# A change to a kernel

A Trainium2 kernel in Tile for eight cores. Each change is traced through the code before it is run; then its result is given, and at the end why.

## The inputs

From the reference program:

~~~python
D_MODEL = 1024
BATCH = 1
SEQ = 2048
DEPTH = 1
D_MIX = D_MODEL
SB_HEADS = 8
SB_HEAD_DIM = 64
SB_WIDTH = SB_HEADS * SB_HEAD_DIM
DF_HEADS = 4
DF_HEAD_DIM = 64
DF_V_DIM = 2 * DF_HEAD_DIM
DF_QK_WIDTH = DF_HEADS * 2 * DF_HEAD_DIM
DF_WIDTH = DF_HEADS * DF_V_DIM
IN_COLS = 4 * SB_WIDTH + 2 * DF_QK_WIDTH + 2 * DF_WIDTH
BLOCK_Q = 128
EPS = 1e-6
kernel_name = "hybrid_stickbreak_diffattn_adaln_block"
_drawn_inputs = setup_float32
def setup_float32(seed: int = 0) -> dict:
    key = jax.random.key(0)
    ks = jax.random.split(key, 16)
    f32 = jnp.float32
    d = D_MODEL
    return {
        "x": jax.random.normal(ks[0], (BATCH, SEQ, d), f32),
        "c": jax.random.normal(ks[1], (BATCH, d), f32),
        "norm_g": 1.0 + 0.02 * jax.random.normal(ks[2], (DEPTH, d), f32),
        "w_ada": 0.5 * d ** -0.5 * jax.random.normal(ks[3], (DEPTH, d, 3 * d), f32),
        "b_ada": 0.01 * jax.random.normal(ks[4], (DEPTH, 3 * d), f32),
        "w_in": d ** -0.5 * jax.random.normal(ks[5], (DEPTH, d, IN_COLS), f32),
        "q_norm_g": 1.0 + 0.02 * jax.random.normal(ks[6], (DEPTH, DF_HEAD_DIM), f32),
        "k_norm_g": 1.0 + 0.02 * jax.random.normal(ks[7], (DEPTH, DF_HEAD_DIM), f32),
        "lambda_q1": 0.1 * jax.random.normal(ks[8], (DEPTH, DF_HEAD_DIM), f32),
        "lambda_k1": 0.1 * jax.random.normal(ks[9], (DEPTH, DF_HEAD_DIM), f32),
        "lambda_q2": 0.1 * jax.random.normal(ks[10], (DEPTH, DF_HEAD_DIM), f32),
        "lambda_k2": 0.1 * jax.random.normal(ks[11], (DEPTH, DF_HEAD_DIM), f32),
        "subln_g": 1.0 + 0.02 * jax.random.normal(ks[12], (DEPTH, DF_V_DIM), f32),
        "w_out": D_MIX ** -0.5 * jax.random.normal(ks[13], (DEPTH, D_MIX, d), f32),
    }
def setup_float32(seed=0):
    import zlib
    import numpy as np
    out = dict(_drawn_inputs(seed))
    spreads = {}
    factors = {'norm_g': 6.337,
     'b_ada': 6.082,
     'q_norm_g': 8.0,
     'k_norm_g': 8.0,
     'lambda_q1': 5.718,
     'lambda_k1': 64.0,
     'lambda_q2': 64.0,
     'subln_g': 36.298,
     'lambda_k2': 8.0}
    for name, (base, spread) in spreads.items():
        noise = np.random.default_rng([zlib.crc32(name.encode()), seed]).standard_normal(out[name].shape)
        drawn = base * np.exp(spread * noise) if base else spread * noise
        out[name] = __import__('jax').numpy.asarray(drawn.astype(out[name].dtype))
    for name, factor in factors.items():
        out[name] = (out[name] * factor).astype(out[name].dtype)
    return out
def setup_inputs():
    return {k: jnp.asarray(v).astype(jnp.bfloat16) for k, v in setup_float32(0).items()}
~~~

## The kernel

This version passes the check below.

~~~python
import math
import ml_dtypes
import numpy as np
import concourse.bass as bass
from concourse import mybir
from concourse.libnrt import TRN2_NUM_CORES_PER_NODE, PhysicalAddress, get_dma_mask_from_physical, logical_to_physical_core_id
AF = mybir.ActivationFunctionType
OP = mybir.AluOpType
AX = mybir.AxisListType
BF = mybir.dt.bfloat16
FH = mybir.dt.float16
F32 = mybir.dt.float32
ALL = ("core_a", "core_b", "hbm")
GROUPS = [list(range(8))]
NEG = -1.0e30
EPS = 1e-6
LAM_INIT = 0.8 - 0.6 * math.exp(0.0)
NW = 576
C_SQ, C_SK, C_DQ, C_DK, C_SV, C_SG, C_DG, C_DV = 0, 64, 128, 192, 256, 320, 384, 448
def input_shard_spec():
    return {"w_ada": (None, None, ALL), "b_ada": (None, ALL)}
def _tables():
    i = np.arange(128)
    r, c = i[:, None], i[None, :]
    ident = (r == c).astype(np.float32)
    m_ge = np.where(r >= c, NEG, 0.0)
    m_gt = np.where(r > c, NEG, 0.0)
    m_lt = np.where(c > r, NEG, 0.0)
    bft = np.stack([ident, m_ge, m_gt, m_lt, -m_ge], 1).astype(ml_dtypes.bfloat16)
    tri = (r >= c).astype(np.float32)
    dmat = (r == c - 1).astype(np.float32) - ident
    edge = ((r == 127) & (c == 0)).astype(np.float32)
    shift = (r == c - 1).astype(np.float32)
    ones = np.ones((128, 128), np.float32)
    fht = np.stack([ident, tri, 0.5 * dmat, 0.5 * edge, 0.5 * shift, ones], 1).astype(np.float16)
    s = np.arange(2048)
    slope = np.stack([(2.0 ** (-2.0 * (core // 2 + 1))) * s for core in range(8)]).astype(np.float16)
    parity = np.array([[1.0 - core % 2, core % 2] for core in range(8)], np.float32)
    return bft, fht, slope, parity
def kernel(tc, ins, outs):
    nc = tc.nc
    out = outs[0]
    x, w_in, w_out, w_ada = ins["x"], ins["w_in"], ins["w_out"], ins["w_ada"]
    bft_np, fht_np, slope_np, par_np = _tables()
    bft_d = nc.inline_tensor(bft_np, name="tab_bf")
    fht_d = nc.inline_tensor(fht_np, name="tab_fh")
    slope_d = nc.inline_tensor(slope_np, name="tab_slope")
    par_d = nc.inline_tensor(par_np, name="tab_par")
    mm = nc.tensor.matmul
    ET = mybir.EngineType
    with (
        tc.sbuf_pool(name="const", bufs=1) as cp,
        tc.sbuf_pool(name="work", bufs=2) as wp,
        tc.sbuf_pool(name="work4", bufs=4) as wp4,
        tc.sbuf_pool(name="works", bufs=10) as wps,
        tc.psum_pool(name="big", bufs=6) as pb,
        tc.psum_pool(name="acc", bufs=1) as pa,
        tc.manual_schedule(engines={ET.Activation, ET.PE, ET.DVE, ET.Pool}),
    ):
        pid = nc.sync.partition_id()
        pid2, pidm = pid // 2, pid % 2
        def big(dtype=F32, shape=(128, 512)):
            return pb.tile(list(shape), dtype, tag="big", name="big")
        pre = tc.sbuf_pool(name="pre", bufs=1)
        pp = pre.__enter__()
        bft = cp.tile([128, 5, 128], BF, name="bft")
        fht = cp.tile([128, 6, 128], FH, name="fht")
        xo = pp.tile([128, 2, 1024], BF, name="xo")
        wa = pp.tile([128, 8, 384], BF, name="wa")
        W = pp.tile([128, 8, NW], BF, name="W")
        cT = cp.tile([128, 8], BF, name="cT")
        ba = cp.tile([128, 3], BF, name="ba")
        ng = cp.tile([128, 8], BF, name="ng")
        w3 = w_in[0, :, :].rearrange("(k p) c -> p k c", p=128)
        def load_x(h, eng, p):
            for c in (2 * h, 2 * h + 1):
                eng.dma_start(out=xo[(c % 2) * 64 : (c % 2) * 64 + 64, h, :], in_=x[0, bass.ds(p * 64 + c * 512, 64), :])
        load_x(0, nc.sync, pid)
        nc.sync.dma_start(out=wa[:], in_=w_ada[0, :, :].rearrange("(k p) c -> p k c", p=128))
        nc.scalar.dma_start(out=cT[:], in_=ins["c"][0, :].rearrange("(k p) -> p k", p=128), allow_slow_non_contiguous=True)
        nc.scalar.dma_start(out=ba[:], in_=ins["b_ada"][0, :].rearrange("(k p) -> p k", p=128), allow_slow_non_contiguous=True)
        nc.scalar.dma_start(out=fht[:, 0, :], in_=fht_d[:, 0, :])
        for c0, src in ((C_SQ, 0), (C_SK, 512), (C_DQ, 2048), (C_DK, 2560)):
            nc.sync.dma_start(out=W[:, :, c0 : c0 + 64], in_=w3[:, :, bass.ds(pid * 64 + src, 64)])
        nc.sync.dma_start(out=ng[:], in_=ins["norm_g"][0, :].rearrange("(k p) -> p k", p=128), allow_slow_non_contiguous=True)
        apid = nc.scalar.partition_id()
        apid2, apidm = apid // 2, apid % 2
        def second_loads():
            load_x(1, nc.scalar, apid)
            for c0, width, src in ((C_SV, 64, apid * 64 + 1024), (C_SG, 64, apid * 64 + 1536), (C_DV, 128, apid2 * 128 + 3072), (C_DG, 64, apid * 64 + 3584)):
                nc.scalar.dma_start(out=W[:, :, c0 : c0 + width], in_=w3[:, :, bass.ds(src, width)])
            nc.scalar.dma_start(out=fht[:, 1:6, :], in_=fht_d[:, 1:6, :])
            nc.scalar.dma_start(out=bft[:], in_=bft_d[:])
        QA = cp.tile([128, 2048], FH, name="QA")
        KA = cp.tile([128, 2048], FH, name="KA")
        qT = cp.tile([128, 2048], FH, name="qT")
        kT = cp.tile([128, 2048], FH, name="kT")
        phalf = cp.tile([128, 8], F32, name="phalf")
        nc.vector.memset(phalf[:], -0.5)
        warm = cp.tile([128, 1], F32, name="warm")
        nc.scalar.activation(warm[:], phalf[:, 0:1], AF.Square)
        gq = cp.tile([64, 2], BF, name="gq")
        nc.sync.dma_start(out=gq[:, 0:1], in_=ins["q_norm_g"][0, :].unsqueeze(1))
        nc.sync.dma_start(out=gq[:, 1:2], in_=ins["k_norm_g"][0, :].unsqueeze(1))
        lamv = cp.tile([128, 4, 64], BF, name="lamv")
        for i, n in enumerate(("lambda_q1", "lambda_k1", "lambda_q2", "lambda_k2")):
            nc.sync.dma_start(out=lamv[:, i, :], in_=ins[n][0:1, :].broadcast_to([128, 64]))
        for t in (KA, QA, qT, kT):
            nc.vector.memset(t[64:128, :], 0.0)
        nc.gpsimd.memset(KA[96:97, :], 1.0)
        nc.gpsimd.memset(QA[64:65, :], 1.0)
        Y = cp.tile([128, 16, 584], FH, name="Y")
        nc.vector.memset(Y[:, :, NW : NW + 8], 1.0)
        onf = cp.tile([128, 128], F32, name="onf")
        nc.vector.memset(onf[:], 1.0)
        nc.sync.dma_start(out=KA[64:65, :], in_=slope_d[bass.ds(pid, 1), :])
        subg = cp.tile([128, 64], BF, name="subg")
        nc.sync.dma_start(out=subg[:], in_=ins["subln_g"][0:1, bass.ds(pidm * 64, 64)].broadcast_to([128, 64]))
        par = cp.tile([128, 2], F32, name="par")
        nc.sync.dma_start(out=par[:], in_=par_d[bass.ds(pid, 1), :].broadcast_to([128, 2]))
        ident, m_ge, m_gt, m_lt, p_ge = (bft[:, i, :] for i in range(5))
        identh, tri, dmat, edge, shift, ones = (fht[:, i, :] for i in range(6))
        small = cp.tile([128, 3], F32, name="small")
        pm = big()
        for j in range(3):
            for k in range(8):
                mm(pm[:, j : j + 1], wa[:, k, j * 128 : (j + 1) * 128], cT[:, k : k + 1], start=k == 0, stop=k == 7)
        ss = cp.tile([128, 2], F32, name="ss")
        rr = cp.tile([128, 2], F32, name="rr")
        xs = pp.tile([128, 2, 1024], FH, name="xs")
        xTo = pp.tile([128, 4, 8, 64], FH, name="xTo")
        xT = [cp.tile([128, 8, 8, 64], FH, name=f"xT{c}") for c in range(4)]
        alls = cp.tile([128, 8, 3], F32, name="alls")
        def prep(h):
            sq = pp.tile([128, 1024], BF, name=f"sqx{h}")
            nc.scalar.activation(sq[:], xo[:, h, :], AF.Square, accum_out=ss[:, h : h + 1])
            nc.vector.tensor_scalar(ss[:, h : h + 1], ss[:, h : h + 1], 1.0 / 1024, EPS, OP.mult, OP.add)
            nc.gpsimd.tensor_tensor(rr[:, h : h + 1], ss[:, h : h + 1], phalf[:, 0:1], OP.pow)
            nc.vector.tensor_scalar_mul(xs[:, h, :], xo[:, h, :], rr[:, h : h + 1])
        def prep_t(h):
            tp = big(FH, (128, 8, 128))
            for k in range(8):
                nc.tensor.transpose(tp[:, k, :], xs[:, h, k * 128 : (k + 1) * 128], identh)
            tv = tp[:].rearrange("p k (t s) -> p t k s", t=2)
            nc.vector.tensor_copy(xTo[:, 2 * h, :, :], tv[:, 0, :, :])
            nc.scalar.copy(xTo[:, 2 * h + 1, :, :], tv[:, 1, :, :])
        nc.vector.tensor_tensor(small[:], pm[:, 0:3], ba[:], OP.add)
        prep(0)
        prep_t(0)
        mod = cp.tile([128, 24], F32, name="mod")
        A = cp.tile([128, 8], F32, name="A")
        shb = pp.tile([128, 8, 128], FH, name="shb")
        Wp = cp.tile([128, 8, NW], FH, name="Wp")
        bias = cp.tile([128, NW], F32, name="bias")
        accn = [0]
        def acc_bank():
            accn[0] += 1
            return pa.tile([128, 512], F32, name="accA" if accn[0] % 2 else "accB")
        QK, VG = (0, 256), (256, NW)
        def proj(b, part, fill=()):
            a, e = part
            c, i = b // 4, b % 4
            ps = acc_bank()
            fill = list(fill)
            for k in range(8):
                lt = xT[c][:, k, 2 * i : 2 * i + 2, :].rearrange("p r s -> p (r s)")
                mm(ps[:, 0 : e - a], lt, Wp[:, k, a:e], start=k == 0, stop=k == 7)
                if k % 2 and fill:
                    fill.pop(0)()
            nc.vector.tensor_tensor(Y[:, b, a:e], ps[:, 0 : e - a], bias[:, a:e], OP.add)
            for u in fill:
                u()
        def fold(part, groups):
            a, e = part
            pbias = big()
            for c0, width in groups:
                for k in range(8):
                    mm(pbias[:, c0 - a : c0 - a + width], shb[:, k, :], W[:, k, c0 : c0 + width], start=k == 0, stop=k == 7)
            for k in range(8):
                nc.vector.tensor_scalar_mul(Wp[:, k, a:e], W[:, k, a:e], A[:, k : k + 1])
            (nc.vector.tensor_copy if part == QK else nc.scalar.copy)(bias[:, a:e], pbias[:, 0 : e - a])
        ns, yns = {}, {}
        gqk = cp.tile([64, 1], F32, name="gqk")
        def norms_a(c, hf):
            yq = Y[:, 4 * c + 2 * hf : 4 * c + 2 * hf + 2, C_DQ : C_DQ + 128]
            if hf == 0:
                ns[c] = wp.tile([128, 8], F32, name="s2n")
            sq = wp.tile([128, 2, 128], F32, name="sqn")
            nc.vector.tensor_tensor(sq[:], yq, yq, OP.mult)
            s1 = wp.tile([128, 4], F32, name="s1n")
            nc.vector.tensor_reduce(s1[:], sq[:].rearrange("p b (j d) -> p (b j) d", j=2), AX.X, OP.add)
            nc.vector.tensor_scalar(s1[:], s1[:], 1.0 / 64, EPS, OP.mult, OP.add)
            nc.gpsimd.tensor_tensor(ns[c][:, 4 * hf : 4 * hf + 4], s1[:], phalf[:, 0:4], OP.pow)
        def norms_b(c):
            bs = slice(4 * c, 4 * c + 4)
            yn = yns[c] = wp.tile([128, 4, 2, 64], FH, name="yn")
            nc.vector.tensor_tensor(
                yn[:], Y[:, bs, C_DQ : C_DQ + 128].rearrange("p b (j d) -> p b j d", j=2),
                ns[c][:].rearrange("p (b j) -> p b j", j=2).unsqueeze(3).broadcast_to([128, 4, 2, 64]), OP.mult,
            )
        def transposes(c):
            q0 = c * 512
            yn = yns[c]
            tp = big(FH, (128, 8, 128))
            for i in range(4):
                nc.tensor.transpose(tp[:, 4 + i, :], Y[:, 4 * c + i, C_SQ : C_SQ + 128], identh)
            for i in range(4):
                nc.tensor.transpose(tp[:, i, :], yn[:, i, :, :].rearrange("p j d -> p (j d)"), identh)
            tpf = tp[:].rearrange("p a s -> p (a s)")
            nc.scalar.mul(qT[0:64, q0 : q0 + 512], tpf[0:64, 512:1024], 0.125)
            nc.scalar.copy(kT[0:64, q0 : q0 + 512], tpf[64:128, 512:1024])
            nc.vector.tensor_scalar_mul(QA[0:64, q0 : q0 + 512], tpf[0:64, 0:512], gqk[:])
            nc.vector.tensor_copy(KA[0:64, q0 : q0 + 512], tpf[64:128, 0:512])
        with tc.collective(replica_groups=GROUPS, shared_outs=[alls[:]] + [t[:] for t in xT], sems=5) as cc:
            def gather(c):
                cc.remote_dma_broadcast_einops(xT[c][:], xTo[:, c, :, :], remote_sem=cc.sems[c], repeat="R p k s -> S p k R s")
            cc.remote_dma_broadcast_einops(alls[:], small[:], remote_sem=cc.sems[4], repeat="R p f -> S p R f")
            gather(0)
            cc.wait_inc(cc.sems[4], 16, acquire=[alls[:]])
            gather(1)
            second_loads()
            nc.vector.tensor_copy(mod[:].rearrange("p (r j) -> p r j", j=3), alls[:])
            nc.vector.tensor_scalar_add(A[:], mod[:, 8:16], 1.0)
            nc.vector.tensor_tensor(A[:], A[:], ng[:], OP.mult)
            nc.vector.tensor_copy(shb[:], mod[:, 0:8].unsqueeze(2).broadcast_to([128, 8, 128]))
            fold(QK, ((C_SQ, 64), (C_SK, 64), (C_DQ, 64), (C_DK, 64)))
            cc.wait_inc(cc.sems[0], 16, acquire=[xT[0][:]])
            cc.wait_inc(cc.sems[1], 16, acquire=[xT[1][:]])
            proj(0, QK)
            proj(1, QK)
            norms_a(0, 0)
            proj(2, QK)
            prep(1)
            proj(3, QK)
            norms_a(0, 1)
            proj(4, QK)
            proj(5, QK)
            fold(VG, ((C_SV, 64), (C_SG, 64), (C_DV, 128), (C_DG, 64)))
            norms_b(0)
            prep_t(1)
            gather(2)
            gather(3)
            norms_a(1, 0)
            nc.vector.scalar_tensor_tensor(gqk[:], gq[:, 0:1], 0.125, gq[:, 1:2], OP.mult, OP.mult)
            proj(6, QK)
            transposes(0)
            proj(7, QK)
            norms_a(1, 1)
            cc.wait_inc(cc.sems[2], 16, acquire=[xT[2][:]])
            cc.wait_inc(cc.sems[3], 16, acquire=[xT[3][:]])
        lp = cp.tile([128, 2, 64], F32, name="lp")
        nc.vector.tensor_tensor(lp[:], lamv[:, 0::2, :], lamv[:, 1::2, :], OP.mult)
        ls = cp.tile([128, 2], F32, name="ls")
        nc.vector.tensor_reduce(ls[:], lp[:], AX.X, OP.add)
        nc.vector.tensor_scalar_min(ls[:], ls[:], 88.0)
        le, lam, nlam, kap, fac, epsk, thr = (cp.tile([128, 2 - (n > 0)], F32, name=f"dc{n}") for n in range(7))
        def head_constants():
            nc.scalar.activation(le[:], ls[:], AF.Exp)
            v = nc.vector
            return [
                lambda: v.scalar_tensor_tensor(lam[:], le[:, 0:1], LAM_INIT, le[:, 1:2], OP.add, OP.subtract),
                lambda: v.tensor_scalar_mul(nlam[:], lam[:], -1.0),
                lambda: v.tensor_tensor(kap[:], lam[:], nlam[:], OP.max),
                lambda: v.tensor_scalar_max(kap[:], kap[:], 1.0),
                lambda: v.reciprocal(kap[:], kap[:]),
                lambda: v.scalar_tensor_tensor(fac[:], nlam[:], par[:, 1:2], par[:, 0:1], OP.mult, OP.add),
                lambda: v.tensor_tensor(fac[:], fac[:], kap[:], OP.mult),
                lambda: v.tensor_scalar(epsk[:], kap[:], kap[:], EPS, OP.mult, OP.mult),
                lambda: v.tensor_scalar_mul(thr[:], kap[:], 2.0**60),
                lambda: v.tensor_scalar_max(epsk[:], epsk[:], 1.0e-30),
                lambda: v.tensor_scalar(thr[:], thr[:], thr[:], 2.0, OP.mult, OP.mult),
            ]
        pre.__exit__(None, None, None)
        late = tc.sbuf_pool(name="late", bufs=1, reuse_waits="tile")
        lp_ = late.__enter__()
        wr = lp_.tile([128, 8, 512], BF, name="wr")
        xr = cp.tile([128, 4, 512], BF, name="xr")
        def late_loads():
            nc.scalar.dma_start(out=wr[:], in_=w_out[0, :, :].rearrange("(k p) c -> p k c", p=128)[:, :, bass.ds(apidm * 512, 512)])
            for c in range(4):
                nc.scalar.dma_start(out=xr[:, c, :], in_=x[0, bass.ds(apid2 * 128 + c * 512, 128), bass.ds(apidm * 512, 512)])
        dv = cp.tile([128, 16, 64], FH, name="dv")
        Gs = [cp.tile([128, 4, 128], FH, name=f"Gs{i}") for i in range(2)]
        send = [lp_.tile([128, 4, 2, 256], FH, name=f"send{i}") for i in range(2)]
        send_f = send[1][:].rearrange("p j t f -> p (j t f)")
        send_d = send_f[:, 0:1536].rearrange("p (j t f) -> p j t f", t=2, f=192)
        send_s = send_f[:, 1536:2048].rearrange("p (j t f) -> p j t f", t=2, f=64)
        sps = [cp.tile([128, 1280 + 2048 * c], FH, name=f"sp{c}") for c in range(4)]
        recv = [xT[2 + c // 2][:, 4 * (c % 2) : 4 * (c % 2) + 4, :, :].rearrange("p a k s -> p (a k s)").rearrange("p (r f) -> p r f", f=256) for c in range(4)]
        recv_f = recv[3].rearrange("p r f -> p (r f)")
        recv_d = recv_f[:, 0:1536].rearrange("p (r f) -> p r f", f=192)
        recv_s = recv_f[:, 1536:2048].rearrange("p (r f) -> p r f", f=64)
        full = [xT[c % 2][:].rearrange("p r k s -> p r (k s)").bitcast(BF) for c in range(4)]
        def sp_view(c, i):
            f = max(0, i - 4 * c)
            base = i * 512 if f == 0 else 4 * c * 512 + sum(512 - 128 * g for g in range(f))
            return sps[c][:, base : base + 512 - 128 * f], f
        def vdiff(c):
            pd = big()
            for i in range(4):
                b = 4 * c + i
                o = pd[:, i * 64 : i * 64 + 64]
                mm(o, dmat, Y[:, b, C_SV : C_SV + 64], start=True, stop=b == 0)
                if b > 0:
                    mm(o, edge, Y[:, b - 1, C_SV : C_SV + 64], start=False, stop=True)
            nc.scalar.copy(dv[:, 4 * c : 4 * c + 4, :], pd[:, 0:256].rearrange("p (b d) -> p b d", d=64))
        def scores(c, i, lhs, rhs, kk, mask):
            f = max(0, i - 4 * c)
            ps = big()
            diag = i >= 4 * c
            mm(ps[:, 128 * f : 512], lhs[0:kk, i * 128 : i * 128 + 128], rhs[0:kk, c * 512 + 128 * f : c * 512 + 512], start=True, stop=not diag)
            if diag:
                mm(ps[:, 128 * f : 128 * f + 128], ident, mask, start=False, stop=True)
            return ps, f
        def sp_unit(c, i):
            ps, f = scores(c, i, kT, qT, 128, m_ge)
            nc.scalar.activation(sp_view(c, i)[0], ps[:, 128 * f : 512], AF.Softplus)
        def max_units(c):
            mx = wp.tile([128, 4, 4], F32, name="mx")
            units = []
            def unit(i, t):
                b = 4 * c + i
                nk = (b + 1) * 128
                s0 = t * 512
                w = min(512, nk - s0)
                last = s0 + w == nk
                ps = big()
                mm(ps[:, 0:w], QA[0:96, b * 128 : b * 128 + 128], KA[0:96, s0 : s0 + w], start=True, stop=not last)
                if last:
                    mm(ps[:, w - 128 : w], ident, m_lt, start=False, stop=True)
                nc.vector.tensor_reduce(mx[:, i, t : t + 1], ps[:, 0:w], AX.X, OP.max)
            negm = wp.tile([128, 4], FH, name="negm")
            def fin_a():
                m1 = wp.tile([128, 4], F32, name="m1")
                nc.vector.tensor_reduce(m1[:], mx[:, :, 0 : c + 1], AX.X, OP.max)
                nc.vector.tensor_scalar_mul(negm[:], m1[:], -1.0)
            def fin_b():
                pr = big()
                for i in range(4):
                    mm(pr[:, i * 128 : i * 128 + 128], negm[:, i : i + 1].broadcast_to([128, 128]), identh, start=True, stop=True)
                nc.vector.tensor_copy(QA[96:97, c * 512 : c * 512 + 512], pr[96:97, :])
            for i in range(4):
                for t in range(c + 1):
                    units.append(lambda i=i, t=t: unit(i, t))
            return units, fin_a, fin_b
        def fill_units(c):
            sp = [lambda i=i: sp_unit(c, i) for i in range(4 * c + 3, -1, -1)]
            mxu, fin_a, fin_b = max_units(c)
            units = []
            for a, b in zip(sp, mxu):
                units += [a, b]
            assert len(sp) == len(mxu)
            units.append(lambda: (fin_a(), after(1, fin_b)))
            return units
        subs = cp.tile([128, 64], F32, name="subs")
        nc.vector.tensor_scalar_mul(subs[:], subg[:], 0.5 * (1.0 - LAM_INIT))
        Wo = lp_.tile([128, 8, 512], FH, name="Wo")
        dg = lp_.tile([128, 4, 128], F32, name="dg")
        gb = lp_.tile([128, 512], F32, name="gb")
        def gate_a():
            gsel = cp.tile([128, 4], F32, name="gsel")
            nc.vector.tensor_scalar_mul(gsel[:], mod[:, 16:20], par[:, 0:1])
            nc.vector.scalar_tensor_tensor(gsel[:], mod[:, 20:24], par[:, 1:2], gsel[:], OP.mult, OP.add)
            for k in range(4):
                nc.vector.tensor_scalar_mul(dg[:, k, :], ident, gsel[:, k : k + 1])
        def gate_b():
            pg = big()
            for k in range(4):
                mm(pg[:, k * 128 : k * 128 + 128], onf[:], dg[:, k, :], start=True, stop=True)
            nc.scalar.copy(gb[:], pg[:])
        def gate_c():
            for k in range(8):
                nc.gpsimd.tensor_tensor(Wo[:, k, :], wr[:, k, :], gb[:], OP.mult)
        def run(n):
            for u in queue[:n]:
                u()
            del queue[:n]
        sums = {}
        def sum_unit(c, i):
            if i == 0:
                return
            spv, f = sp_view(c, i)
            Sn = wps.tile([128, 512], FH, name="S")
            eng = nc.gpsimd if c < 2 else nc.vector
            if i == 4 * c + 3:
                eng.tensor_copy(Sn[:, 128 * f : 512], spv)
            else:
                So, sf = sums[c, i + 1]
                eng.tensor_tensor(Sn[:, 128 * sf : 512], So[:, 128 * sf : 512], spv[:, 128 * (sf - f) :], OP.add)
                if sf > f:
                    eng.tensor_copy(Sn[:, 128 * f : 128 * sf], spv[:, 0 : 128 * (sf - f)])
            sums[c, i] = (Sn, f)
        queue, deferred = [], []
        def step(b, part, n=0):
            proj(b, part, queue[:n])
            del queue[:n]
            for wait, u in list(deferred):
                if wait == 0:
                    u()
            deferred[:] = [(wait - 1, u) for wait, u in deferred if wait]
        def after(n, fn, *args):
            deferred.append((n, lambda: fn(*args)))
        def ready(c):
            transposes(c)
            after(0, lambda: queue.extend(fill_units(c)))
        queue.extend(fill_units(0))
        step(0, VG)
        norms_b(1)
        step(1, VG, 3)
        step(2, VG, 3)
        ready(1)
        step(3, VG, 3)
        after(0, vdiff, 0)
        late_loads()
        step(4, VG)
        gate_a()
        for b in (5, 6, 7):
            step(b, VG, 3)
        after(0, vdiff, 1)
        step(8, QK, 1)
        gate_b()
        step(9, QK, 1)
        norms_a(2, 0)
        step(10, QK, 1)
        step(11, QK, 1)
        norms_a(2, 1)
        step(8, VG, 2)
        step(9, VG, 2)
        norms_b(2)
        step(10, VG)
        ready(2)
        step(11, VG)
        gate_c()
        after(0, vdiff, 2)
        step(12, QK, 3)
        step(13, QK, 3)
        norms_a(3, 0)
        step(14, QK, 3)
        step(15, QK, 3)
        norms_a(3, 1)
        for u in [(c, i) for c in range(2) for i in range(4 * c + 3, -1, -1)]:
            sum_unit(*u)
        run(8)
        norms_b(3)
        run(4)
        transposes(3)
        step(12, VG)
        old = list(queue)
        rest = []
        mxu, fin_a, fin_b = max_units(3)
        for n in range(16):
            rest.append(lambda n=n: sp_unit(3, 15 - n))
            if n > 5 and n != 9:
                rest.append(mxu.pop(0))
        step(13, VG, len(old))
        queue.extend(rest)
        step(14, VG, 4)
        step(15, VG, 4)
        for n, u in enumerate(queue):
            u()
            if n == 3:
                vdiff(3)
        queue.clear()
        for _, u in deferred:
            u()
        mxu += [fin_a, lambda: None, fin_b]
        def gates(c):
            bs = slice(4 * c, 4 * c + 4)
            e = wp.tile([128, 4, 128], F32, name="e", bufs=1)
            nc.scalar.activation(e[:], Y[:, bs, C_SG : C_SG + 128], AF.Tanh, scale=0.5)
            nc.vector.scalar_tensor_tensor(Gs[c % 2][:], e[:], 1.0, Y[:, bs, C_SG : C_SG + 128], OP.add, OP.mult)
            dst = send_d[:, :, :, 128:192] if c == 3 else send[c % 2][:, :, :, 192:256]
            nc.vector.tensor_tensor(
                dst, Gs[c % 2][:, :, 64:128].unsqueeze(2).broadcast_to([128, 4, 2, 64]),
                subs[:].unsqueeze(1).unsqueeze(1).broadcast_to([128, 4, 2, 64]), OP.mult,
            )
        def stage_a(kind, c, i):
            if kind == "d":
                psd, f = scores(c, i, KA, QA, 97, m_gt)
                P = wp4.tile([128, 512], FH, name="P")
                nc.scalar.activation(P[:, 128 * f : 512], psd[:, 128 * f : 512], AF.Exp)
                return P, f
            spv, f = sp_view(c, i)
            first = i == 4 * c + 3
            pc = big()
            diag = i >= 4 * c
            mm(pc[:, 128 * f : 512], tri, spv, start=True, stop=first and not diag)
            if not first:
                So, sf = sums[c, i + 1]
                mm(pc[:, 128 * sf : 512], ones, So[:, 128 * sf : 512], start=False, stop=not diag)
            if diag:
                mm(pc[:, 128 * f : 128 * f + 128], ident, p_ge, start=False, stop=True)
            Wt = wp4.tile([128, 512], FH, name="Wt")
            nc.scalar.activation(Wt[:, 128 * f : 512], pc[:, 128 * f : 512], AF.Exp, scale=-1.0)
            return Wt, f
        accs = {}
        def stage_b(kind, c, i, res):
            P, f = res
            if kind == "d" and i == 4 * c + 3:
                accs["A"] = pa.tile([128, 512], F32, name="accA")
                accs["B"] = pa.tile([128, 512], F32, name="accB")
                accs["sA"] = accs["sB"] = False
            accA, accB = accs["A"], accs["B"]
            def acc_mm(bank, o, lhsT, rhs):
                st = not accs["s" + bank]
                accs["s" + bank] = True
                mm(o, lhsT, rhs, start=st, stop=False, skip_group_check=True)
            if kind == "d":
                for j in range(f, 4):
                    o = accB[:, j * 129 : j * 129 + 129] if j < 3 else accA[:, 256:385]
                    acc_mm("B" if j < 3 else "A", o, P[:, j * 128 : j * 128 + 128], Y[:, i, C_DV : C_DV + 129])
                return
            if i == 4 * c + 3:
                for j in range(4):
                    b = 4 * c + j
                    acc_mm("A", accA[:, j * 64 : j * 64 + 64], shift, Y[:, b, C_SV : C_SV + 64])
                    if b > 0:
                        acc_mm("A", accA[:, j * 64 : j * 64 + 64], edge, Y[:, b - 1, C_SV : C_SV + 64])
            for j in range(f, 4):
                acc_mm("A", accA[:, j * 64 : j * 64 + 64], P[:, j * 128 : j * 128 + 128], dv[:, i, :])
        def exchange(rv, sd):
            with tc.collective(replica_groups=GROUPS, shared_outs=[rv], sems=1) as cc:
                inc = cc.remote_dma_broadcast_einops(rv, sd.rearrange("p j t f -> p (j t) f"), remote_sem=cc.sems[0], rearrange="R p S f -> S p R f")
                cc.wait_inc(cc.sems[0], inc, acquire=[rv])
        def finalize_d(c, dst, aA, aB):
            rs = wp.tile([128, 4], F32, name="rs")
            nc.vector.reciprocal(rs[:, 0:3], aB.rearrange("p (b d) -> p b d", d=129)[:, :, 128])
            nc.vector.reciprocal(rs[:, 3:4], aA[:, 128:129])
            nc.vector.tensor_scalar_mul(rs[:], rs[:], fac[:])
            for j in range(4):
                src = (aB[:, j * 129 : j * 129 + 128] if j < 3 else aA[:, 0:128]).unsqueeze(1).broadcast_to([128, 2, 128])
                if c < 3 and j < 2:
                    nc.scalar.mul(dst[:, j, :, :], src, rs[:, j : j + 1])
                else:
                    nc.vector.tensor_scalar_mul(dst[:, j, :, :], src, rs[:, j : j + 1])
        def finalize_s(c, dst, aA):
            nc.vector.tensor_tensor(
                dst, aA.rearrange("p (b d) -> p b d", d=64).unsqueeze(2).broadcast_to([128, 4, 2, 64]),
                Gs[c % 2][:, :, 0:64].unsqueeze(2).broadcast_to([128, 4, 2, 64]), OP.mult,
            )
        def finalize(c):
            sd = send[c % 2]
            aS = wp.tile([128, 772], F32, name="aS", bufs=1)
            nc.vector.tensor_copy(aS[:, 0:385], accs["A"][:, 0:385])
            nc.scalar.copy(aS[:, 385:772], accs["B"][:, 0:387])
            finalize_d(c, sd[:, :, :, 64:192], aS[:, 256:385], aS[:, 385:772])
            finalize_s(c, sd[:, :, :, 0:64], aS[:, 0:256])
            exchange(recv[c], sd[:])
        final = []
        def final_cc():
            if not final:
                halves = [full[3].rearrange("p r (h f) -> p h r f", h=2)[:, h] for h in range(2)]
                bufs = [recv_d, recv_s, full[2]] + halves
                ctx = tc.collective(replica_groups=GROUPS, shared_outs=bufs, sems=5)
                final.extend((ctx, ctx.__enter__(), halves))
            return final[1]
        def last_exchange(rv, sd, sem):
            cc = final_cc()
            inc = cc.remote_dma_broadcast_einops(rv, sd.rearrange("p j t f -> p (j t) f"), remote_sem=cc.sems[sem], rearrange="R p S f -> S p R f")
            cc.wait_inc(cc.sems[sem], inc, acquire=[rv])
        def last_d():
            aS = wp.tile([128, 772], F32, name="aS", bufs=1)
            nc.vector.tensor_copy(aS[:, 256:385], accs["A"][:, 256:385])
            finalize_d(3, send_d[:, :, :, 0:128], aS[:, 256:385], accs["B"][:, 0:387])
            last_exchange(recv_d, send_d, 0)
        def last_s():
            finalize_s(3, send_s, accs["A"][:, 0:256])
            last_exchange(recv_s, send_s, 1)
        fins = [{} for _ in range(4)]
        def finish_norm(c):
            fin = fins[c]
            if c == 3:
                ro = recv_d.rearrange("p (h j) f -> p h j f", j=2)
                rg = ro[:, :, :, 128:192]
            else:
                rv = recv[c].rearrange("p (h j) f -> p h j f", j=2)
                ro, rg = rv[:, :, :, 64:192], rv[:, :, :, 192:256]
                sbm = fin["sbm"] = wp.tile([128, 8, 64], FH, name="sbm", bufs=1)
                nc.vector.tensor_copy(sbm[:], recv[c][:, :, 0:64])
            o = wp.tile([128, 4, 128], F32, name="o", bufs=1)
            nc.vector.tensor_tensor(o[:], ro[:, :, 0, 0:128], ro[:, :, 1, 0:128], OP.add)
            sq = wp.tile([128, 4, 128], F32, name="sq", bufs=1)
            s1 = wp.tile([128, 4], F32, name="s1")
            for i in range(4):
                if c == 3:
                    nc.vector.scalar_tensor_tensor(sq[:, i, :], o[:, i, :], 1.0 / 128, o[:, i, :], OP.mult, OP.mult, accum_out=s1[:, i : i + 1])
                else:
                    nc.scalar.activation(sq[:, i, :], o[:, i, :], AF.Square, scale=128.0**-0.5, accum_out=s1[:, i : i + 1])
            fin["x"] = (o, s1, rg)
        def finish_norm2(c):
            fin = fins[c]
            o, s1, rg = fin["x"]
            s2 = wp.tile([128, 4], F32, name="s2")
            nc.vector.tensor_scalar_add(s2[:], s1[:], epsk[:])
            s3 = wp.tile([128, 4], F32, name="s3")
            nc.gpsimd.tensor_tensor(s3[:], s2[:], phalf[:, 0:4], OP.pow)
            fin["y"] = (o, s1, s3, rg)
        def finish_mix(c):
            fin = fins[c]
            o, s1, s3, rg = fin["y"]
            nc.vector.scalar_tensor_tensor(s3[:], s1[:], thr[:], s3[:], OP.is_lt, OP.mult)
            mix = wp.tile([128, 4, 128], BF, name="mix", bufs=1)
            for i in range(4):
                nc.vector.scalar_tensor_tensor(
                    mix[:, i, :].rearrange("p (j d) -> p j d", j=2), o[:, i, :].rearrange("p (j d) -> p j d", j=2),
                    s3[:, i : i + 1], rg[:, i, :, :], OP.mult, OP.mult,
                )
            fin["mix"] = mix
        def finish_sb(c):
            fin = fins[c]
            tp = big(FH, (128, 4, 128))
            for i in range(4):
                sb = recv_s if c == 3 else fin["sbm"]
                nc.tensor.transpose(tp[:, i, :], sb[:, 2 * i : 2 * i + 2, :].rearrange("p j d -> p (j d)"), identh)
            mixT = wp.tile([128, 4, 128], FH, name="mixT", bufs=1)
            (nc.scalar.copy if c == 3 else nc.vector.tensor_copy)(mixT[:], tp[:])
            fin["T"] = mixT
        def finish_df(c):
            fin = fins[c]
            mix = fin["mix"]
            tpb = big(BF, (128, 4, 128))
            for i in range(4):
                nc.tensor.transpose(tpb[:, i, :], mix[:, i, :], ident)
            mixTb = wp.tile([128, 4, 128], BF, name="mixTb", bufs=1)
            nc.vector.tensor_copy(mixTb[:], tpb[:])
            fin["Tb"] = mixTb
        def out_sb(c):
            fin = fins[c]
            if c < 3:
                fin["po"] = big()
            for k in range(4):
                mm(fin["po"][:], fin["T"][:, k, :], Wo[:, k, :], start=k == 0, stop=False)
        def out_df(c):
            fin = fins[c]
            if c == 3:
                fin["po"] = pa.tile([128, 512], F32, name="accB")
            for k in range(4):
                mm(fin["po"][:], fin["Tb"][:, k, :], Wo[:, k + 4, :], start=c == 3 and k == 0, stop=k == 3)
            if c == 3:
                xd = fin["xd"] = wp.tile([128, 512], F32, name="xd", bufs=1)
                nc.vector.tensor_tensor(xd[:], fin["po"][:], xr[:, c, :], OP.add)
        node = TRN2_NUM_CORES_PER_NODE
        def route(arm):
            first = arm.logical % node - arm.logical % 8
            phys = [logical_to_physical_core_id(first + r, arm.node_id_4, trn_type="TRN2") for r in range(8)]
            masks = [get_dma_mask_from_physical(p, phys[0]) for p in phys]
            return arm.logical % 8, PhysicalAddress.from_phys(phys[0]), masks
        def to_rank0(pieces):
            cc = final_cc()
            sems = cc.sems[3:5]
            for arm in tc.SwitchCoreId([ET.Pool], n=4 * node):
                rank, pa, masks = route(arm)
                for (d, src), sem in zip(pieces, sems):
                    cc.remote_dma(d[:, rank, :], src, remote_sem=sem, pid=pa.pnc, routing_id=pa.rid, dma_engine_mask=masks[rank])
                for (d, _), sem in zip(pieces, sems):
                    if rank == 0:
                        cc.wait_inc(sem, sum(m.bit_count() for m in masks), acquire=[d])
            final[0].__exit__(None, None, None)
        def last_out():
            fin = fins[3]
            halves = []
            for h in range(2):
                cs = slice(h * 256, h * 256 + 256)
                po = big()
                for k in range(4):
                    mm(po[:, 0:256], fin["T"][:, k, :], Wo[:, k, cs], start=k == 0, stop=k == 3)
                res = wp.tile([128, 256], BF, name="resh")
                nc.vector.tensor_tensor(res[:], po[:, 0:256], fin["xd"][:, cs], OP.add)
                halves.append((final[2][h], res[:]))
            to_rank0(halves)
            for h, (d, _) in enumerate(halves):
                for t, eng in enumerate((nc.sync, nc.scalar)):
                    c0 = t * 512 + h * 256
                    eng.dma_start(
                        out=out[0, 3 * 512 : 4 * 512, c0 : c0 + 256].rearrange("(j p) f -> p j f", p=128),
                        in_=d.rearrange("p (j t) f -> p j t f", t=2)[:, :, t, :],
                    )
        def finish_out(c):
            fin = fins[c]
            po = fin["po"]
            res = wp.tile([128, 512], BF, name="res")
            nc.vector.tensor_tensor(res[:], po[:], xr[:, c, :], OP.add)
            fl = full[c]
            if c == 2:
                cc = final_cc()
                inc = cc.remote_dma_broadcast_einops(fl, res[:], remote_sem=cc.sems[2], repeat="R p f -> S p R f")
                fin["wait"] = lambda: cc.wait_inc(cc.sems[2], inc, acquire=[fl])
                return
            with tc.collective(replica_groups=GROUPS, shared_outs=[fl], sems=1) as cc:
                inc = cc.remote_dma_broadcast_einops(fl, res[:], remote_sem=cc.sems[0], repeat="R p f -> S p R f")
                cc.wait_inc(cc.sems[0], inc, acquire=[fl])
            write(c)
        def write(c):
            fl = full[c]
            nc.sync.dma_start(
                out=out[0, c * 512 : c * 512 + 512, :].rearrange("(j p) m -> p j m", p=128),
                in_=fl.rearrange("p (j t) f -> p j (t f)", t=2),
            )
        order = [(k, c, i) for c in range(3) for i in range(4 * c + 3, -1, -1) for k in "ds"]
        order += [(k, 3, i) for k in "ds" for i in range(15, -1, -1)]
        s_units = [(c, i) for k, c, i in order if k == "s"]
        LA, LS = 4, 5
        pend, later = {}, {}
        next_sum = 12
        consts = head_constants()
        def at(m, fn, *args):
            later.setdefault(m, []).append(lambda: fn(*args))
        for n in range(len(order) + LA):
            if n < len(order):
                k, c, i = order[n]
                if k == "s":
                    want = s_units.index((c, i)) + LS
                    while next_sum <= min(want, len(s_units) - 1):
                        sum_unit(*s_units[next_sum])
                        next_sum += 1
                if mxu and n >= 12 and n % 3 == 0:
                    mxu.pop(0)()
                pend[n] = stage_a(k, c, i)
                for fn in consts[:2]:
                    fn()
                del consts[:2]
                if k == "d" and i == (10 if c == 3 else 4 * c + 1):
                    gates(c)
            m = n - LA
            if m >= 0:
                k, c, i = order[m]
                stage_b(k, c, i, pend.pop(m))
                if c < 3 and i == 0 and k == "s":
                    finalize(c)
                    d = (22, 16, 8)[c]
                    steps = (0, 2, 3, 6, 7, 9, 11, 12)
                    fns = (finish_norm, finish_norm2, finish_sb, finish_mix, out_sb, finish_df, out_df, finish_out)
                    for t, fn in zip(steps, fns):
                        at(m + d + t, fn, c)
                if c == 3 and i == 0 and k == "d":
                    last_d()
                    for t, fn in ((6, finish_norm), (6, finish_norm2), (8, finish_mix)):
                        at(m + t, fn, 3)
                for fn in later.pop(m, []):
                    fn()
        last_s()
        fins[2]["wait"]()
        write(2)
        for m in sorted(later):
            for fn in later[m]:
                fn()
        finish_df(3)
        out_df(3)
        idle = big()
        for k in range(8):
            mm(idle[:], identh, Wo[:, k, :], start=True, stop=True)
        finish_sb(3)
        last_out()
        late.__exit__(None, None, None)
~~~

## The check

Each version is built for the chip and then run in the instruction-level simulator with its race detector on. The run must end, and the outputs must be finite and agree with the reference within bounds. A version can fail by a data race, a semaphore race, a deadlock, NaN or inf, wrong values, a read of memory that it has not written, or a refusal by the build. The simulator fills memory that was never written with NaN and refuses most reads of bytes that still belong to an earlier tile. Tile gives a tile its slot at its first write; tiles of one tag take their slots in the order in which the code first writes them, while other ready work may be reordered; a deadlock over slots is found when the kernel is built.

## Change 1, to the kernel above

~~~diff
--- before.py
+++ after.py
@@ -52,7 +52,7 @@
         tc.sbuf_pool(name="const", bufs=1) as cp,
         tc.sbuf_pool(name="work", bufs=2) as wp,
         tc.sbuf_pool(name="work4", bufs=4) as wp4,
-        tc.sbuf_pool(name="works", bufs=10) as wps,
+        tc.sbuf_pool(name="works", bufs=19) as wps,
         tc.psum_pool(name="big", bufs=6) as pb,
         tc.psum_pool(name="acc", bufs=1) as pa,
         tc.manual_schedule(engines={ET.Activation, ET.PE, ET.DVE, ET.Pool}),
@@ -136,6 +136,7 @@
             nc.scalar.activation(sq[:], xo[:, h, :], AF.Square, accum_out=ss[:, h : h + 1])
             nc.vector.tensor_scalar(ss[:, h : h + 1], ss[:, h : h + 1], 1.0 / 1024, EPS, OP.mult, OP.add)
             nc.gpsimd.tensor_tensor(rr[:, h : h + 1], ss[:, h : h + 1], phalf[:, 0:1], OP.pow)
+        def prep_x(h):
             nc.vector.tensor_scalar_mul(xs[:, h, :], xo[:, h, :], rr[:, h : h + 1])
         def prep_t(h):
             tp = big(FH, (128, 8, 128))
@@ -146,6 +147,7 @@
             nc.scalar.copy(xTo[:, 2 * h + 1, :, :], tv[:, 1, :, :])
         nc.vector.tensor_tensor(small[:], pm[:, 0:3], ba[:], OP.add)
         prep(0)
+        prep_x(0)
         prep_t(0)
         mod = cp.tile([128, 24], F32, name="mod")
         A = cp.tile([128, 8], F32, name="A")
@@ -235,6 +237,7 @@
             norms_a(0, 1)
             proj(4, QK)
             proj(5, QK)
+            prep_x(1)
             fold(VG, ((C_SV, 64), (C_SG, 64), (C_DV, 128), (C_DG, 64)))
             norms_b(0)
             prep_t(1)
@@ -376,12 +379,11 @@
                 u()
             del queue[:n]
         sums = {}
-        def sum_unit(c, i):
+        def sum_unit(eng, c, i):
             if i == 0:
                 return
             spv, f = sp_view(c, i)
             Sn = wps.tile([128, 512], FH, name="S")
-            eng = nc.gpsimd if c < 2 else nc.vector
             if i == 4 * c + 3:
                 eng.tensor_copy(Sn[:, 128 * f : 512], spv)
             else:
@@ -438,8 +440,8 @@
         step(14, QK, 3)
         step(15, QK, 3)
         norms_a(3, 1)
-        for u in [(c, i) for c in range(2) for i in range(4 * c + 3, -1, -1)]:
-            sum_unit(*u)
+        for u in [(c, i) for c in range(3) for i in range(4 * c + 3, -1, -1)][:20]:
+            sum_unit(nc.gpsimd, *u)
         run(8)
         norms_b(3)
         run(4)
@@ -450,7 +452,7 @@
         mxu, fin_a, fin_b = max_units(3)
         for n in range(16):
             rest.append(lambda n=n: sp_unit(3, 15 - n))
-            if n > 5 and n != 9:
+            if n > 2:
                 rest.append(mxu.pop(0))
         step(13, VG, len(old))
         queue.extend(rest)
@@ -470,7 +472,7 @@
             nc.scalar.activation(e[:], Y[:, bs, C_SG : C_SG + 128], AF.Tanh, scale=0.5)
             nc.vector.scalar_tensor_tensor(Gs[c % 2][:], e[:], 1.0, Y[:, bs, C_SG : C_SG + 128], OP.add, OP.mult)
             dst = send_d[:, :, :, 128:192] if c == 3 else send[c % 2][:, :, :, 192:256]
-            nc.vector.tensor_tensor(
+            nc.gpsimd.tensor_tensor(
                 dst, Gs[c % 2][:, :, 64:128].unsqueeze(2).broadcast_to([128, 4, 2, 64]),
                 subs[:].unsqueeze(1).unsqueeze(1).broadcast_to([128, 4, 2, 64]), OP.mult,
             )
@@ -529,12 +531,9 @@
             nc.vector.tensor_scalar_mul(rs[:], rs[:], fac[:])
             for j in range(4):
                 src = (aB[:, j * 129 : j * 129 + 128] if j < 3 else aA[:, 0:128]).unsqueeze(1).broadcast_to([128, 2, 128])
-                if c < 3 and j < 2:
-                    nc.scalar.mul(dst[:, j, :, :], src, rs[:, j : j + 1])
-                else:
-                    nc.vector.tensor_scalar_mul(dst[:, j, :, :], src, rs[:, j : j + 1])
+                nc.vector.tensor_scalar_mul(dst[:, j, :, :], src, rs[:, j : j + 1])
         def finalize_s(c, dst, aA):
-            nc.vector.tensor_tensor(
+            (nc.gpsimd if c < 2 else nc.vector).tensor_tensor(
                 dst, aA.rearrange("p (b d) -> p b d", d=64).unsqueeze(2).broadcast_to([128, 4, 2, 64]),
                 Gs[c % 2][:, :, 0:64].unsqueeze(2).broadcast_to([128, 4, 2, 64]), OP.mult,
             )
@@ -578,14 +577,11 @@
                 sbm = fin["sbm"] = wp.tile([128, 8, 64], FH, name="sbm", bufs=1)
                 nc.vector.tensor_copy(sbm[:], recv[c][:, :, 0:64])
             o = wp.tile([128, 4, 128], F32, name="o", bufs=1)
-            nc.vector.tensor_tensor(o[:], ro[:, :, 0, 0:128], ro[:, :, 1, 0:128], OP.add)
+            (nc.gpsimd if c < 2 else nc.vector).tensor_tensor(o[:], ro[:, :, 0, 0:128], ro[:, :, 1, 0:128], OP.add)
             sq = wp.tile([128, 4, 128], F32, name="sq", bufs=1)
             s1 = wp.tile([128, 4], F32, name="s1")
             for i in range(4):
-                if c == 3:
-                    nc.vector.scalar_tensor_tensor(sq[:, i, :], o[:, i, :], 1.0 / 128, o[:, i, :], OP.mult, OP.mult, accum_out=s1[:, i : i + 1])
-                else:
-                    nc.scalar.activation(sq[:, i, :], o[:, i, :], AF.Square, scale=128.0**-0.5, accum_out=s1[:, i : i + 1])
+                nc.vector.scalar_tensor_tensor(sq[:, i, :], o[:, i, :], 1.0 / 128, o[:, i, :], OP.mult, OP.mult, accum_out=s1[:, i : i + 1])
             fin["x"] = (o, s1, rg)
         def finish_norm2(c):
             fin = fins[c]
@@ -613,7 +609,11 @@
                 sb = recv_s if c == 3 else fin["sbm"]
                 nc.tensor.transpose(tp[:, i, :], sb[:, 2 * i : 2 * i + 2, :].rearrange("p j d -> p (j d)"), identh)
             mixT = wp.tile([128, 4, 128], FH, name="mixT", bufs=1)
-            (nc.scalar.copy if c == 3 else nc.vector.tensor_copy)(mixT[:], tp[:])
+            if c == 3:
+                nc.vector.tensor_copy(mixT[:, 0:2, :], tp[:, 0:2, :])
+                nc.scalar.copy(mixT[:, 2:4, :], tp[:, 2:4, :])
+            else:
+                nc.vector.tensor_copy(mixT[:], tp[:])
             fin["T"] = mixT
         def finish_df(c):
             fin = fins[c]
@@ -701,7 +701,7 @@
         s_units = [(c, i) for k, c, i in order if k == "s"]
         LA, LS = 4, 5
         pend, later = {}, {}
-        next_sum = 12
+        next_sum = 20
         consts = head_constants()
         def at(m, fn, *args):
             later.setdefault(m, []).append(lambda: fn(*args))
@@ -711,7 +711,7 @@
                 if k == "s":
                     want = s_units.index((c, i)) + LS
                     while next_sum <= min(want, len(s_units) - 1):
-                        sum_unit(*s_units[next_sum])
+                        sum_unit(nc.vector, *s_units[next_sum])
                         next_sum += 1
                 if mxu and n >= 12 and n % 3 == 0:
                     mxu.pop(0)()
@@ -728,7 +728,7 @@
                 if c < 3 and i == 0 and k == "s":
                     finalize(c)
                     d = (22, 16, 8)[c]
-                    steps = (0, 2, 3, 6, 7, 9, 11, 12)
+                    steps = (0, 3, 4, 7, 7, 9, 11, 12) if c < 2 else (0, 1, 3, 4, 6, 7, 9, 10)
                     fns = (finish_norm, finish_norm2, finish_sb, finish_mix, out_sb, finish_df, out_df, finish_out)
                     for t, fn in zip(steps, fns):
                         at(m + d + t, fn, c)
@@ -747,7 +747,7 @@
         finish_df(3)
         out_df(3)
         idle = big()
-        for k in range(8):
+        for k in range(5):
             mm(idle[:], identh, Wo[:, k, :], start=True, stop=True)
         finish_sb(3)
         last_out()
~~~

### Trace

1. Hunks in order.
 - `works` goes from 10 to 19 slots of tag `S` (1024 bytes each).
 - `prep` is split: `prep_x(h)` writes `xs[:, h, :]`, called after `prep(0)` and after `proj(5, QK)`.
 - `sum_unit` takes its engine as an argument.
 - The early sum loop covers the first 20 units over c = 0..2, all on `nc.gpsimd`.
 - `rest` takes a max unit for n > 2.
 - The second multiply in `gates` moves to `nc.gpsimd`.
 - `finalize_d` scales on vector only.
 - `finalize_s` runs on `nc.gpsimd` for c < 2.
 - The `o` add in `finish_norm` runs on `nc.gpsimd` for c < 2, and its squares run on vector for every c.
 - `mixT` for c = 3 is filled in two halves by vector and scalar.
 - `next_sum` starts at 20, and later sums go to vector.
 - `steps` changes, and the `idle` loop runs 5 times.

2. Space: nine more `S` slots add 9216 bytes, so the sum is needed. Tiles are padded to 32 bytes.
 - `const`: tables 2816, the four `QA/KA/qT/kT` 16384, `Y` 18688, `xT` 32768, `Wp` 9216, `bias` 2304, `xr` 4096, `dv` 2048, `Gs` 2048. `sps` is 2·(1280+3328+5376+7424) = 34816. `lamv`, `lp` and `onf` are 1536, and the small tiles are 1248. Total 127968.
 - `work`: about 23200, from `sqn` 2048, `yn` 2048, `e` 2048, `aS` 3104, `sbm` 1024, `o` and `sq` 4096, `mix`, `mixT` and `mixTb` 3072, `xd` 2048, `resh` 1024, `res` 2048 and small tiles 640.
 - `work4` 8192 and `works` 19456. Running total 178816.
 - `pre`: `xo` 4096, `wa` 6144, `W` 9216, `xs` 4096, `xTo` 4096, two `sqx` 4096, `shb` 2048, which is 33792. `late` is 28672, smaller, and opens after `pre` closes.
 - The peak is 212608 bytes. The Trainium skill gives roughly 208 KiB usable per partition, which is 212992. A few hundred bytes at most remain, so the total fits, narrowly.

3. `prep_x`: is `xs[:, 1, :]` written before `prep_t(1)` transposes it? `prep_x(1)` comes before `fold(VG, ...)`, and `prep_t(1)` comes after `norms_b(0)`. `rr[:, 1:2]` is written by `prep(1)` after `proj(2, QK)`. `prep_x(0)` sits between `prep(0)` and `prep_t(0)`. Writers precede readers, which closes the split.

4. Slots of `S`: how many are written before any reader frees one? Among the 20 units, c = 0 gives i = 3..0 (3 tiles, since i = 0 returns). c = 1 gives 7..0 (7 tiles), and c = 2 gives 8 units, i = 11..4 (8 tiles). That is 18 tiles in 19 slots, so no slot wait arises in the burst. Later sums start at index 20, `(2, 3)`, the next unit in the list. They run LS = 5 ahead of the `stage_a` uses that release the old tiles. The first trigger is at s index 15, when the tiles of c = 0 and most of c = 1 are already consumed. The slot count holds.

5. Inputs of the burst: `sum_unit(eng, 2, i)` reads `spv` from `sp_view(2, i)`, in `sps[2]`. The only writer of those columns is `sp_unit`, through `nc.scalar.activation(sp_view(c, i)[0], ...)`. Which `sp_unit(2, i)` calls precede the loop? The queue is run by hand.
 - `fill_units(0)`: 4 + 4 + 1 = 9 units. `step(1, VG, 3)`, `step(2, VG, 3)` and `step(3, VG, 3)` take all 9.
 - At the end of `step(3)` the deferred extension adds `fill_units(1)`: 8 + 8 + 1 = 17. Steps 5, 6 and 7 take 9, the QK steps 8 to 11 take 4, and the VG steps 8 and 9 take 4. The queue is empty.
 - `ready(2)` defers the extension, and `step(11, VG)` performs it after `proj`: 12 + 12 + 1 = 25 units, in the order sp 11, max, sp 10, max, and so on.
 - `step(12, QK, 3)` runs sp 11, max, sp 10. Step 13 runs max, sp 9, max. Step 14 runs sp 8, max, sp 7. Step 15 runs max, sp 6, max.

 So when the loop is reached, `sp_unit(2, 11)` to `sp_unit(2, 6)` have been issued, and 13 units remain, starting with sp 5.

6. The loop against that state. Units (2, 11) to (2, 6) read written columns. Unit (2, 5) has f = max(0, 5 − 8) = 0 and base 5·512 = 2560, so it reads columns 2560 to 3071 of `sps[2]`. The line is `eng.tensor_tensor(Sn[:, 128 * sf : 512], So[:, 128 * sf : 512], spv[:, 128 * (sf - f) :], OP.add)`, with `sf` = 0. Unit (2, 4) reads 2048 to 2559.

7. Could another line have filled those columns? The views for i ≥ 8 begin at 4·2·512 = 4096, and those for i = 6 and 7 begin at 3072 and 3584, so neither overlaps 2048 to 3071. No memset touches `sps`, and the tile belongs to a `bufs=1` pool under its own name. `sp_unit(2, 5)` and `sp_unit(2, 4)` come in `run(8)`, which stands after the loop (sp 5, max, sp 4, max, sp 3, max, sp 2, max).

8. Could scheduling rescue the order? Tile draws dependencies from the order in which accesses are traced. A read traced before the write becomes a write-after-read edge, so `sp_unit(2, 5)` must wait for the Pool add. Pool and Activation are also under `manual_schedule`. The read therefore precedes the write on every schedule. Before the change the loop stopped at c = 1, whose `sp` units were all drained by `step(9, VG, 2)`.

9. The remaining places.
 - `mxu`: 13 units are popped for n = 3..15, leaving 3 plus three closing entries. These run at n = 12, 15, 18, 21, 24 and 27. `fin_b` thus fills `QA[96:97]` before the c = 3 "d" scores at n = 48.
 - The new GpSimd operands are `Gs`, `subs`, `send`, `aS` and `recv`, all in SBUF. The PSUM `accs` case, c = 3, stays on vector.
 - The squares use scale 1/128 on the product, equal to (128^−0.5)².
 - In `steps` for c < 2, `finish_mix` and `out_sb` share offset 7, and `finish_df` follows at 9. For c = 2 each producer still precedes its consumer, `finish_sb` at 3 before `out_sb` at 6.
 - The two `mixT` halves both read the one `tp` bank, a pair that Tile serialises within a tensor. `idle` feeds nothing.

10. Weighing: space is tight but fits, and the engine moves are legal. The certain fault is that the 20-unit burst reads `sps[2]` columns 2048 to 3071 before `sp_unit(2, 5)` and `sp_unit(2, 4)` are issued. The bytes there were never written under that tile, so they hold the NaN fill or an earlier tile's data. NaN in the `S` sums would be a consequence; the read itself comes first. The forecast is a failure by a read of unwritten memory.

Verdict before the run: it reads memory that it has not written, or goes out of bounds (chance of passing: 4 in 100).

### Result

The version read memory that it had not written, or went out of bounds.

~~~text
concourse.bass_interp.WorkerFailure: Worker process crashed during simulation: 1 (exit code 1), 2 (exit code 1), 3 (exit code 1), 4 (exit code 1), 5 (exit code 1), 6 (exit code 1), 7 (exit code 1)
Worker 1 raised RuntimeError: Attempt to read data for sbuf tensor sp2_501 (id: 73) accessed memory that's uninitialized
(The other workers' errors are in this exception's `raised`, and on stderr.)
~~~

## Trying a fix

Steps 5 to 7 found this fault: tensor `sp2_501`, reported as uninitialized by worker 1, is `sps[2]`, which burst units (2, 5) and (2, 4) read too early. A repair must place both reads after `run(8)`; moving that call ahead of the loop keeps all 20 units on Pool.

~~~diff
--- before.py
+++ after.py
@@ -441,7 +441,7 @@
         step(15, QK, 3)
         norms_a(3, 1)
+        run(8)
         for u in [(c, i) for c in range(3) for i in range(4 * c + 3, -1, -1)][:20]:
             sum_unit(nc.gpsimd, *u)
-        run(8)
         norms_b(3)
         run(4)
~~~

With `run(8)` first, sp 5 down to sp 2 of c = 2 are traced before the burst, so every view that its 20 units read has a writer. The eight moved units use none of the sums, and the 18 tiles still fit 19 slots of `S`. No space is added. The remaining risk is a second fault in the later hunks, whose new Pool work and offsets the first run had not reached; producers there appear to precede consumers. Chance of passing: 88 in 100.

The patched version passed the check.

The run confirms the order at `run(8)` and, on this one schedule, the whole patched version, which was not run on a chip. No later hunk was tested alone, so none is proven. The patch cures the fault and keeps every part of the change. "A repair must place both reads after `run(8)`" is too strong: sp 5 and sp 4 are its first and third units, so reads after the third suffice.

## Why change 1 failed

The rule is the stated check's: an add may not read memory that no instruction has written. An add therefore has to be traced after the `sp_unit` that fills its columns. The loop's old end at c = 1 gave these lines that order; `[:20]` passed it.

A chip would be harmed too, by the code's order: the Pool adds would take stale bytes into `S`, which later `ones` matmuls use (not run).

The trace in hindsight. The forecast was right, by the real cause. Steps 5 and 6 decided it: the hand run of the queue and the view of (2, 5). Recounted: 9, 17 and 25 units, 12 drained, six sp units done, 13 left; 3 + 7 + 8 = 18 `S` tiles; 13 max units popped and 3 left; the c = 3 "d" scores from n = 48. All agree.

Step 4 understates in "the tiles of c = 0 and most of c = 1 are already consumed": index 15 is (2, 8), and every c = 1 unit (indices 4 to 11) is issued before it, so all of them. The slot finding stands. Step 9's list of new GpSimd operands leaves out `o` and `sps[2]`; both are in SBUF, so its finding stands.

The build's success settles the space doubt of step 2. No step named a second fault, and the patched version showed none in its run.

To carry over. When a change widens a burst that reads tiles filled by a drained queue, count by hand how many filling units have been issued at that line, and compare the last index read with the last index written.
